# A change to a kernel

A Trainium2 kernel in raw Bass. Each change is traced through the code before it is run; then its result is given, and at the end why.

## The inputs

From the reference program:

~~~python
D_MODEL = 1024
BATCH = 1
SEQ = 512
DEPTH = 1
HEAD_DIM = 64
N_HEADS = 8
N_KV_HEADS = 2
GROUP = N_HEADS // N_KV_HEADS
WINDOW = 128
BLOCK = 128
ATTN_SCALE = HEAD_DIM ** -0.5
ATTN_WIDTH = N_HEADS * HEAD_DIM
KV_WIDTH = N_KV_HEADS * HEAD_DIM
CONV_GROUPS = 8
CONV_WIDTH = CONV_GROUPS * 64
CONV_K = 3
IN_WIDTH = ATTN_WIDTH + 2 * KV_WIDTH + 3 * CONV_WIDTH + 2 * D_MODEL
D_FF = 2816
FFN_CONV_K = 3
NORM_EPS = 1e-5
DEPTH_2 = 2
CHUNK = 64
MIX_WIDTH = D_MODEL
ATT_HEADS = 8
ATT_HEAD_DIM = 64
ATT_WIDTH = ATT_HEADS * ATT_HEAD_DIM
LEFT_CHUNKS = 8
BAND = (LEFT_CHUNKS + 1) * CHUNK
REL_CLIP = 256
RET_HEADS = 4
RET_HEAD_DIM = 128
RET_WIDTH = RET_HEADS * RET_HEAD_DIM
SPLIT_WIDTHS = (ATT_WIDTH, ATT_WIDTH, ATT_WIDTH, ATT_WIDTH,
                RET_WIDTH, RET_WIDTH, RET_WIDTH, RET_WIDTH)
IN_WIDTH_2 = sum(SPLIT_WIDTHS)
EPS = 1e-6
ROPE_BASE = 10000.0
NEG_INF = -1e30
_drawn_inputs = setup_inputs
def setup_inputs(seed=0):
    out = dict(first_inputs(seed))
    for name, value in second_inputs(seed + 1).items():
        if name != "x":
            out[name + "_2"] = value
    return out
def setup_inputs(seed=0):
    import zlib
    import numpy as np
    out = dict(_drawn_inputs(seed))
    spreads = {}
    factors = {'sinks': 7.599, 'ffn_norm': 2.922, 'rel_bias_2': 8.0, 'final_gain_2': 2.867}
    for name, (base, spread) in spreads.items():
        noise = np.random.default_rng([zlib.crc32(name.encode()), seed]).standard_normal(out[name].shape)
        drawn = base * np.exp(spread * noise) if base else spread * noise
        out[name] = __import__('jax').numpy.asarray(drawn.astype(out[name].dtype))
    for name, factor in factors.items():
        out[name] = (out[name] * factor).astype(out[name].dtype)
    return out
~~~

## The kernel

This version passes the check below. Parts that the changes do not touch are left out, as marked.

~~~python
from contextlib import ExitStack
import numpy as np
import concourse.bass as bass
from concourse import mybir
F32 = mybir.dt.float32
F32R = mybir.dt.float32r
I32 = mybir.dt.int32
ALU = mybir.AluOpType
ACT = mybir.ActivationFunctionType
P = 128
SEQ = 512
NB = SEQ // P
D = 1024
KT = D // P
# ... lines 15 to 22 left out
IN1, BRANCH, OUT1, UP, DOWN = 0, 34, 42, 50, 94
# ... lines 24 to 26 left out
IN1_TILES = [0, 1, 2, 3, 4, 5, 6, 7, 10, 11, 14, 15, 8, 9, 12, 13, 16, 17] + list(range(18, 34))
# ... lines 28 to 43 left out
FIRST_UNITS = 4
def main_bank(u):
    if FIRST_UNITS <= u < FIRST_UNITS + 3:
# ... lines 47 to 74 left out
def two_pi_parts(scale):
    rest, parts = 2 * np.pi * scale, []
    for _ in range(5):
# ... lines 78 to 82 left out
def two_blocks_kernel(
    nc, x, mix_norm, w_in, b_in, sinks, conv_w, w_attn_branch, w_conv_branch, w_out, ffn_norm, w_up,
    ffn_conv_w, w_down, final_norm, positions_2, norm_gain_2, w_in_2, w_out_2, rel_bias_2,
    final_gain_2, out,
):
# ... lines 88 to 99 left out
    mean = keep("mean", [P, P], F32)
# ... lines 101 to 103 left out
    raw = keep("raw", [P, 2, 8, 256], F32)
    w_hi = keep("w_hi", [P, 4, 8, P], F32R)
    w_lo = keep("w_lo", [P, 4, 8, P], F32R)
    h = keep("h", [P, KT, SEQ], F32)
    x_hi = keep("x_hi", [P, KT, SEQ], F32R)
    x_lo = keep("x_lo", [P, KT, SEQ], F32R)
# ... lines 110 to 136 left out
    x_rows = at("x_rows", [P, NB, D], F32, 0)
# ... lines 138 to 188 left out
    out_rows = at("out_rows", [P, NB, D], F32, 28)
    gain_row = at("gain_row", [P, D], F32, 76)
    main = [nc.alloc_psum_tensor(f"main{i}", [P, SEQ], F32) for i in range(4)]
    aux = [nc.alloc_psum_tensor(f"aux{i}", [P, SEQ], F32) for i in range(4)]
    all_banks = main + aux
# ... lines 194 to 205 left out
    turned_banks = (aux[2], main[3])
    def spans(steps, blocks):
        at, placed = 0, []
        for t, b in steps:
            width = P * len(blocks(b))
            placed.append((t, b, blocks(b), slice(at, at + width)))
            at += width
        return placed
    rounds1 = [spans(steps, lambda b: list(range(max(b - 1, 0), b + 1))) for steps in ROUNDS1]
    rounds2 = [spans(steps, lambda b: list(range(b + 1))) for steps in ROUNDS2]
    def mixed_tile(tile, steps):
        (t, b), (t_last, b_last) = steps[0], steps[-1]
        if t != t_last:
            return tile[:, t:t_last + 1, b * P:(b + 1) * P]
        return tile[:, t, :].rearrange("p (b s) -> p b s", s=P)[:, b:b_last + 1:max(b_last - b, 1), :]
    def block_of(tile, b):
        return tile[:, b * P:(b + 1) * P]
    def key_rows(head):
        return sum_sq[:, head % 2, 0:STATES * P]
    def states(head):
# ... lines 226 to 232 stand in the diff
    mix_loaded = sem("mix_loaded")
    vec_loaded = sem("vec_loaded")
    raw_loaded = [sem("raw_loaded0"), sem("raw_loaded1")]
    bias_loaded = sem("bias_loaded")
    band_stored = sem("band_stored")
    rel_loaded = sem("rel_loaded")
    const_loaded = sem("const_loaded")
    out_stored = sem("out_stored")
    hi_ready = sem("hi_ready")
# ... lines 242 to 247 stand in the diff
    x_turned = sem("x_turned")
    h_ready = sem("h_ready")
    band_ready = sem("band_ready")
    x_hi_ready = sem("x_hi_ready")
    x_ready = sem("x_ready")
    sq_ready = sem("sq_ready")
    sq_added = sem("sq_added")
    final_added = sem("final_added")
    norm_summed = sem("norm_summed")
    norm_inverted = sem("norm_inverted")
    root_ready = sem("root_ready")
    diagonal_ready = sem("diagonal_ready")
    factor_spread = sem("factor_spread")
    factor_ready = sem("factor_ready")
# ... lines 262 to 330 left out
    class Steps:
# ... lines 332 to 334 left out
        def then(self, instruction):
            self.n += 1
            instruction.then_inc(self.semaphore, 1)
# ... lines 338 to 350 left out
    def tile_rows(w, k0, kn, c0, cn):
        return w[k0 * P:(k0 + kn) * P, c0:c0 + cn].rearrange("(k p) c -> p k c", p=P)
# ... lines 353 to 358 left out
    def raw_unit(u):
        if in_rows(u):
            return raw[:, u // 2 % 2, 4 * (u % 2):4 * (u % 2) + 4, :].rearrange("p r (a c) -> p (r a) c", a=2)
        return raw[:, u // 2 % 2, :, (u % 2) * P:(u % 2 + 1) * P]
    def weight_rows(u, k):
        return [w[:, u % 4, 4 * (k % 2):4 * (k % 2) + 4, :].rearrange("p r c -> p (r c)")
                for w in (w_hi, w_lo)]
# ... lines 366 to 368 left out
    def _(sp):
        def panel(n, first, second):
            if n >= 2:
                sp.wait_ge(lo_ready, 2 * n - 2)
            load(n % 2, first, second)
        def load(slot, first, second):
            sp.dma_start(raw[:, slot, 0:4, :], first).then_inc(raw_loaded[slot], 16)
            sp.dma_start(raw[:, slot, 4:8, :], second).then_inc(raw_loaded[slot], 16)
        def projection(n, w, c0):
            panel(n, tile_rows(w, 0, 4, c0, 256), tile_rows(w, 4, 4, c0, 256))
        def x_chunk(c):
            sp.dma_start(x_rows[:, :, 256 * c:256 * c + 256],
                         x[0, :, 256 * c:256 * c + 256].rearrange("(b p) d -> p b d", p=P))\
                .then_inc(x_loaded[c], 16)
        def small_loads():
            rows = lambda v: v.rearrange("(t p) -> t p", p=P)
            sp.dma_start(vec_rows[C_BIN:C_FFN, :], rows(b_in[0])).then_inc(vec_loaded, 16)
            sp.dma_start(vec_rows[C_FFN:C_FIN, :], rows(ffn_norm[0])).then_inc(vec_loaded, 16)
            sp.dma_start(vec_rows[C_FIN:C_GAIN, :], rows(final_norm)).then_inc(vec_loaded, 16)
            sp.dma_start(vec_rows[C_GAIN:C_FGAIN, :],
                          norm_gain_2.rearrange("l (t p) -> (l t) p", p=P)).then_inc(vec_loaded, 16)
            sp.dma_start(vec_rows[C_FGAIN:C_CONV, :], rows(final_gain_2)).then_inc(vec_loaded, 16)
            sp.dma_start(vec_rows[C_CONV:N_COLS, :],
                          conv_w[0].rearrange("j (t p) -> (j t) p", p=P)).then_inc(vec_loaded, 16)
            sp.dma_start(tap_rows[:], ffn_conv_w[0].rearrange("j (t c) -> (j t) c", c=P)
                          .rearrange("(a p) c -> p a c", a=2)).then_inc(vec_loaded, 16)
            sp.dma_start(sink_cols[:], sinks.to_broadcast((P, 8))).then_inc(vec_loaded, 16)
# ... lines 396 to 405 stand in the diff
        x_chunk(1)
# ... lines 407 to 412 stand in the diff
            projection(i, w_in[0], IN1_TILES[2 * i] * P)
            if i == 6:
                sp.wait_ge(band_ready, 1)
                sp.dma_start(band_rows, band[:]).then_inc(band_stored, 16)
        for i in range(4):
            panel(BRANCH // 2 + i, tile_rows(w_attn_branch[0], 0, 4, 256 * i, 256),
                  tile_rows(w_conv_branch[0], 0, 4, 256 * i, 256))
        for i in range(4):
            projection(OUT1 // 2 + i, w_out[0], 256 * i)
        with sp.Fori(0, FF_PASSES) as i:
            counts = snapped(sp, [4 * i + UP - 2, 4 * i + UP])
            columns = snapped(sp, [256 * i, 256 * i + D_FF])
            for part in range(2):
                halves = [w_up[0][512 * j:512 * j + 512, bass.ds(columns[part], 256)]
                          .rearrange("(k p) c -> p k c", p=P) for j in range(2)]
                sp.wait_ge(lo_ready, counts[part])
                load((UP // 2 + part) % 2, *halves)
        for i in range(11):
            pair = []
            for j in (2 * i, 2 * i + 1):
                half, k = j // 11, 2 * (j % 11)
                rows = tile_rows(w_down[0], k, 2, 512 * half, 512)
                pair.append(rows.rearrange("p k (c n) -> p k c n", c=2))
            n = DOWN // 2 + i
            sp.wait_ge(lo_ready, 2 * n - 2)
            for j in range(2):
                dst = raw[:, n % 2, 4 * j:4 * j + 4, :].rearrange("p (k c) n -> p k (c n)", c=2)
                src = pair[j].rearrange("p k c n -> p k (c n)")
                sp.dma_start(dst, src).then_inc(raw_loaded[n % 2], 16)
        def rows_panel(n, w, pair, column):
            sp.wait_ge(lo_ready, 2 * n - 2)
            for e in range(2):
                sp.dma_start(raw[:, n % 2, 4 * e:4 * e + 4, :].rearrange("p (k r) c -> p k (r c)", k=2),
                             tile_rows(w, 2 * (pair + e), 2, column, 512)).then_inc(raw_loaded[n % 2], 16)
# ... lines 447 to 457 left out
        sp.wait_ge(rotated, 8 * LAYERS)
        sp.dma_start(gain_row[:], final_gain_2.rearrange("(a d) -> a d", a=1).to_broadcast((P, D)))\
            .then_inc(gain_loaded, 16)
        for b in range(NB):
            rows = slice(b * P, (b + 1) * P)
            sp.wait_ge(right_ready, b + 1)
            sp.dma_start(out[0, rows, 512:], out_rows[:, b, 512:]).then_inc(out_stored, 16)
            sp.wait_ge(left_ready, b + 1)
            sp.dma_start(out[0, rows, 0:512], out_rows[:, b, 0:512]).then_inc(out_stored, 16)
        sp.wait_ge(out_stored, 32 * NB)
    @block.tensor
    def _(pe):
        def products(u, bank, rows, right_hi, right_lo, first, last, waits=None):
            for j, r in enumerate(rows):
                if waits:
                    waits(j)
                hi, lo = w_hi[:, u % 4, r, :], w_lo[:, u % 4, r, :]
                pe.matmul(bank, hi, right_hi[j], start=first and j == 0, stop=False)
                pe.matmul(bank, hi, right_lo[j], start=False, stop=False)
                done = pe.matmul(bank, lo, right_hi[j], start=False, stop=last and j == len(rows) - 1)
            return done
        def operands_wait(u):
            pe.wait_ge(lo_ready, u + 1)
            if last_use(u) is not None:
                pe.wait_ge(bank_empty, emptied(last_use(u)))
        def project(u, phase, between=None, hi=x_hi, lo=x_lo, ready=x_ready, wait=False):
            operands_wait(u)
            bank = all_banks[main_bank(u)][:]
            for k in range(KT):
                if wait:
                    pe.wait_ge(ready, KT * phase + k + 1)
                done = products(u, bank, [k], [hi[:, k, :]], [lo[:, k, :]], k == 0, k == KT - 1)
                if k == KT - 1:
                    done.then_inc(unit_done, 1)
                if between:
                    between(k + 1)
        def sum_tokens(column, *squared):
            for b in range(NB):
                for j, tile in enumerate(squared):
                    done = pe.matmul(aux[3][:, column + b:column + b + 1], tile[:, b * P:(b + 1) * P],
                                     mean[:, 0:1], start=j == 0, stop=j == len(squared) - 1)
            return done
        def sum_norm(count, norms=1):
            pe.wait_ge(sq_added, count)
            if norms == 2:
                pe.wait_ge(final_added, KT)
            for which in range(norms):
                done = sum_tokens(NB * which, sum_sq[:, which, :])
            done.then_inc(norm_summed, 1)
# ... lines 507 to 511 left out
        def spread_factor(index):
            pe.wait_ge(diagonal_ready, index + 1)
            if index == 3:
                pe.wait_ge(factor_ready, 3)
            spread_diagonal().then_inc(factor_spread, 1)
# ... lines 517 to 520 left out
        def mix(n, spans, value, turned):
# ... lines 522 to 524 left out
            for step, (t, b, blocks, columns) in enumerate(spans):
                for j, kb in enumerate(blocks):
                    for half in range(2):
                        rows = slice(64 * half, 64 * half + 64)
                        column = columns.start + j * P
                        done = pe.matmul(aux[3][rows, step * P:(step + 1) * P], value(t, kb, half),
# ... lines 531 to 541 left out
        def score(n, spans, queries, keys):
            for t, b, blocks, columns in spans:
                query = queries[:, t, b * P:(b + 1) * P]
                key = keys(t)[:, blocks[0] * P:(blocks[-1] + 1) * P]
                for half in range(2):
                    if n >= 1 and columns.start == 0:
                        pe.wait_ge(peaked, 2 * n - 1 + half)
                    rows = slice(64 * half, 64 * half + 64)
                    done = pe.matmul(aux[half][:, columns], query[rows], key[rows], start=True, stop=True)
                    if columns == spans[-1][3]:
                        done.then_inc(scored, 1)
        def attention_slot(r, first, rounds, queries, keys, value, soft, turned):
            if 2 <= r < len(rounds) + 2:
                turn(first + r - 2, r - 2, rounds[r - 2], soft)
            if r < len(rounds):
# ... lines 557 to 567 stand in the diff
        def turn_x(k):
            pe.wait_ge(x_loaded[k // 2], 16)
            if k == 3:
                pe.wait_ge(cols_ready, 1)
            if k >= 4:
                pe.wait_ge(h_ready, k - 3)
            for b in range(NB):
# ... lines 575 to 596 stand in the diff
        pe.transpose(aux[0][:, 0:N_COLS], vec_rows[:], ident[0:N_COLS, 0:N_COLS])
        for a in range(2):
            done = pe.transpose(aux[0][:, 128 + 66 * a:194 + 66 * a], tap_rows[:, a, :],
                                ident[0:66, 0:66])
        done.then_inc(vec_turned, 1)
        for u, k in ((0, 6), (1, 6), (0, 7), (1, 7), (2, 6), (2, 7), (3, 6), (3, 7)):
            first_products(u, k)
        def slot1(r):
            if r == 0:
                pe.wait_ge(v_ready, 1)
            if r == 2:
                pe.wait_ge(bank_empty, emptied(ATT1 - 1))
            attention_slot(r, 0, rounds1, q1, lambda t: k_twice[:, t // 2, :],
                           lambda t, kb, half: v_rows[:, kb, t // 2, :], soft1, turned1)
        sum_norm(KT)
        pe.wait_ge(cols_ready, 2)
        for u in range(IN1 + FIRST_UNITS, BRANCH):
            def between(k, u=u):
                if k == 4 and u == 5:
                    spread_factor(0)
                if k == 4 and ATT1 <= u < ATT1 + len(ROUNDS1) + 3:
                    slot1(u - ATT1)
            project(u, 0, between)
            if u == 8:
                pe.wait_ge(biased, 6)
                turn_v()
        for u in range(BRANCH, OUT1):
            operands_wait(u)
            if u == BRANCH:
                pe.wait_ge(attn_ready, 4)
                pe.wait_ge(conv_ready, 4)
                pe.wait_ge(mixed_read, len(ROUNDS1))
            products(u, main[u % 4][:], range(4), [attn_hi[:, k, :] for k in range(4)],
                     [attn_lo[:, k, :] for k in range(4)], True, True)
            products(u, aux[u % 4][:], range(4, 8), [conv_hi[:, k, :] for k in range(4)],
                     [conv_lo[:, k, :] for k in range(4)], True, True).then_inc(unit_done, 1)
# ... lines 633 to 643 stand in the diff
            for part in range(4):
                u = UP + part
                pe.wait_ge(lo_ready, weights[part])
                pe.wait_ge(bank_empty, banks[part])
                products(u, main[u % 4][:], range(KT), [x_hi[:, k, :] for k in range(KT)],
                         [x_lo[:, k, :] for k in range(KT)], True, True).then_inc(unit_done, 1)
        for u in range(DOWN, IN2):
            panel, c = divmod(u - DOWN, 2)
            pe.wait_ge(lo_ready, u + 1)
            for j in (2 * panel, 2 * panel + 1):
                half, k = j // 11, 2 * (j % 11)
                if half == 1 and k == 0 and c == 0:
                    pe.wait_ge(bank_empty, emptied(DOWN - 1))
                pe.wait_ge(g_ready, k + 2)
                for ch in range(2):
                    bank = (main if half else aux)[2 * c + ch][:]
                    done = products(u, bank, [4 * (j % 2) + ch, 4 * (j % 2) + 2 + ch],
# ... lines 661 to 669 left out
        for layer in range(LAYERS):
# ... lines 671 to 740 left out
            def value_products(u, b, k):
                bank = main[b][:]
                hi, lo = weight_rows(u, k)
                x, rest = [t[:, k, b * P:(b + 1) * P] for t in (x_hi, x_lo)]
                pe.matmul(bank, x, hi, start=k == 0, stop=False)
                pe.matmul(bank, rest, hi, start=False, stop=False)
                return pe.matmul(bank, x, lo, start=False, stop=k == KT - 1)
            for i in range(VALUE_UNITS):
                u, pair = u0 + i, (2 * (i % 4), 2 * (i % 4) + 1)
                pe.wait_ge(lo_ready, u + 1)
                whole = i % 4 in (0, 3)
                for k in pair:
                    if i < 4:
                        pe.wait_ge(x_ready, KT * (2 + layer) + (k + 1 if layer else 4 if k < 4 else 8))
# ... lines 755 to 757 left out
                if whole:
                    for b in range(NB):
                        if i % 4 == 0:
                            pe.wait_ge(bank_empty, emptied(u - 4 + b))
                        for k in pair:
# ... lines 763 to 766 left out
                if i == 1:
                    sum_norm((3 + layer) * KT, 2 - layer)
                if i == 3:
                    spread_factor(2 + 2 * layer)
                if i == 5 and layer == 0:
                    spread_factor(3)
                if layer == LAYERS - 1 and i >= TURN_H:
                    turn_h(i - TURN_H)
            for i in range(VALUE_UNITS, 32):
                u = u0 + i
                def between(k, i=i):
                    if 8 * i + k in ATT2_SLOTS:
                        slot2(ATT2_SLOTS.index(8 * i + k))
                    if k % 4 == 0 and 2 * i + k // 4 - 1 >= 43:
                        ret_slot(2 * i + k // 4 - 1 - 43)
                project(u, 2 + layer, between)
                if layer == LAYERS - 1 and TURN_H <= i < TURN_H + KT:
                    turn_h(i - TURN_H)
            if layer < LAYERS - 1:
                for u in (u0 + 32, u0 + 33):
                    operands_wait(u)
                    for k in range(KT - 1):
                        if u == u0 + 32:
                            pe.wait_ge(y_ready, KT * layer + k + 1)
                        products(u, main[u % 4][:], [k], [y_hi[:, k, :]], [y_lo[:, k, :]], k == 0, False)
# ... lines 792 to 794 left out
                for u in (u0 + 32, u0 + 33):
                    products(u, main[u % 4][:], [KT - 1], [y_hi[:, KT - 1, :]], [y_lo[:, KT - 1, :]],
                             False, True).then_inc(unit_done, 1)
                for i in range(2, 8):
                    project(u0 + 32 + i, layer, hi=y_hi, lo=y_lo)
        def row_products(v, b, k):
            u, bank = ROWS + v, (main if v < 4 else aux)[b][:]
            hi, lo = weight_rows(u, k)
            y, rest = [t[:, k, b * P:(b + 1) * P] for t in (y_hi, y_lo)]
            pe.matmul(bank, y, hi, start=k == 0, stop=False)
            pe.matmul(bank, rest, hi, start=False, stop=False)
            return pe.matmul(bank, y, lo, start=False, stop=k == KT - 1)
        for v in range(6):
            pe.wait_ge(lo_ready, ROWS + v + 1)
# ... lines 809 to 818 left out
        pe.wait_ge(lo_ready, UNITS)
# ... lines 820 to 824 left out
    def _(act):
        steps = Steps(act, scalar_step)
# ... lines 827 to 830 left out
        act.wait_ge(ident_ready, 1)
        preload(ACT.Copy)
        def split(u, loaded=None, done=None):
# ... lines 834 to 836 left out
            act.wait_ge(raw_loaded[n % 2], 32 * (n // 2 + 1) - 16 if loaded is None else loaded)
            if u >= 4:
                act.wait_ge(unit_done, u - 3 if done is None else done)
            act.activation(w_hi[:, u % 4, :, :], raw_unit(u), ACT.Copy).then_inc(hi_ready, 1)
        def input_tile(n, k, gain):
            act.activation(x_hi[:, k, :], h[:, k, :], ACT.Copy, scale=gain).then_inc(x_hi_ready, 1)
# ... lines 843 to 857 left out
        def spread(index, target):
            act.wait_ge(factor_spread, index + 1)
            act.activation(target, aux[3][:], ACT.Copy).then_inc(factor_ready, 1)
        def exps(n, r, spans, soft, sinks=False):
            for half in range(2):
                act.wait_ge(peak_ready, 2 * n + half + 1)
                for step, (t, b, blocks, columns) in enumerate(spans):
                    which = (slice(None), n % 2, half, slice(step, step + 1))
# ... lines 866 to 868 left out
                    block = soft(r, half)[:, columns]
                    done = act.activation(block, block, ACT.Exp, bias=neg_peak[which],
                                          accum_out=total[which])
                done.then_inc(exp_ready, 1)
        def copy_turned(n, spans, turned):
            if n >= 2:
                act.wait_ge(mixed, n - 1)
            width = spans[-1][3].stop
            for half in range(2):
                act.wait_ge(probs_turned, 2 * n + half + 1)
                done = act.activation(turned[:, half, 0:width], turned_banks[half][:, 0:width], ACT.Copy)
            done.then_inc(turned_ready, 1)
        def attention_slot(r, first, rounds, soft, turned, sinks):
            if 2 <= r < len(rounds) + 2:
# ... lines 883 to 893 stand in the diff
                .then_inc(x_hi_ready, 1)
        def square_x(k):
            act.wait_ge(h_ready, k + 1)
# ... lines 897 to 912 stand in the diff
        act.wait_ge(cols_ready, 2)
        split(4)
        split(5)
        norm_root(0, 1)
        split(6)
        split(7)
        spread(0, factor[:])
        def slot1(r):
            attention_slot(r, 0, rounds1, soft1, turned1, True)
        def attn_round(t):
            act.wait_ge(mixed_read, 2 * t + 2)
            act.activation(attn_hi[:, t, :], q1[:, t, :], ACT.Copy).then_inc(attn_hi_ready, 1)
        for u in range(IN1, BRANCH):
            tile = IN1_TILES[u]
# ... lines 927 to 929 left out
            if u >= FIRST_UNITS:
                split(u + 4)
            bias = cols[:, C_BIN + tile:C_BIN + tile + 1]
            if u < 6:
                act.wait_ge(bank_empty, u + 1)
                row = q1[:, u, :] if u < 4 else k_raw[:] if u == 4 else v_raw[:]
                if u == 4:
                    steps.then(act.activation(row, row, ACT.Identity, bias=bias))
                    steps.settle()
                    for g in range(2):
                        for half in range(2):
                            done = act.activation(k_twice[64 * half:64 * half + 64, g, :],
                                                  k_raw[64 * g:64 * g + 64, :], ACT.Copy)
# ... lines 943 to 945 left out
            if u == 9:
                act.wait_ge(v_turned, 1)
                turned_v = aux[3][:].rearrange("p (b g d) -> p b g d", b=NB, g=2)
                act.activation(v_rows[:], turned_v, ACT.Copy).then_inc(v_ready, 1)
# ... lines 950 to 953 left out
            if u in (11, 12, 17, 18):
                t = (11, 12, 17, 18).index(u)
                act.wait_ge(conv_made, t + 1)
                act.activation(conv_hi[:, t, :], conv_f[:], ACT.Copy).then_inc(conv_hi_ready, 1)
# ... lines 958 to 967 left out
        for u in range(BRANCH, OUT1):
# ... lines 969 to 974 left out
            act.activation(merged_hi[:, m, :], gates[:, m, :], ACT.Copy).then_inc(merged_hi_ready, 1)
        for u in range(OUT1, UP):
# ... lines 977 to 986 left out
        def finish_value(part, k, count):
            act.wait_ge(g_made, count)
            act.activation(g_hi[:, bass.ds(k, 1), :].rearrange("p k s -> p (k s)"), val_y[:, part, :],
                           ACT.Copy).then_inc(g_hi_ready, 1)
        def feed_forward(i, first):
            units = snapped(act, [4 * i + UP + j for j in range(5)])
            panels = snapped(act, [32 * i + 32 * ((UP + 4 + 2 * j) // 4 + 1) - 16 for j in range(2)])
# ... lines 994 to 998 left out
            steps.then(act.activation(last_taps[:], pass_taps(slice(2, 3), i), ACT.Copy))
            for part in range(4):
                u = UP + part
# ... lines 1002 to 1010 left out
                act.activation((gate_y if part < 2 else val_y)[:, part % 2, :],
                               up_in[:, part % 2, 2:SEQ + 2], ACT.Copy,
# ... lines 1013 to 1028 left out
        for u in range(DOWN, IN2):
# ... lines 1030 to 1037 left out
            if panel in (5, 10):
                n0 = (0 if panel == 5 else 4) + 2 * c
                for n in (n0, n0 + 1):
                    k = DOWN_ORDER[n]
                    act.wait_ge(bank_empty, DOWN + n + 1)
                    act.activation(x_hi[:, k, :], h[:, k, :], ACT.Copy, scale=gg[:, k:k + 1])\
                        .then_inc(x_hi_ready, 1)
# ... lines 1045 to 1048 left out
        for layer in range(LAYERS):
# ... lines 1050 to 1052 left out
            def ret_slot(r, layer=layer):
                head, phase = divmod(r, 4)
                n = 4 * layer + head
                if phase >= 1 and head < RET_HEADS:
                    act.wait_ge(ret_state_made, STATES * n + phase)
                    act.activation(block_of(states(head), phase - 1), aux[1][:, 0:P], ACT.Copy)\
# ... lines 1059 to 1069 left out
                if phase == 0 and head >= 2:
                    act.wait_ge(ret_turned, n - 1)
                    act.activation(rq[:, head - 2, :], aux[3][:], ACT.Copy).then_inc(ret_normed, 1)
# ... lines 1073 to 1086 left out
            for i in range(32):
                u = u0 + i
                if i == 3:
                    act.wait_ge(root_ready, 3 + layer)
                    for b in range(NB):
# ... lines 1092 to 1095 left out
                        act.activation(v2[:, b, :], main[b][:], ACT.Copy,
                                       scale=r_tok[:, 1 - layer, b:b + 1]).then_inc(bank_empty, 1)
                slot(2 * i)
                if 17 <= i < 25:
# ... lines 1100 to 1103 left out
                    act.activation(swapped(n)[0:64, :], straight(n)[64:128, :], ACT.Copy)
                    act.activation(swapped(n)[64:128, :], straight(n)[0:64, :], ACT.Copy)\
                        .then_inc(swap_ready, 1)
                slot(2 * i + 1)
                if layer == LAYERS - 1 and TURN_H <= i < TURN_H + KT:
                    k = i - TURN_H
                    act.wait_ge(h_turned, k + 1)
                    act.activation(h[:, k, :], aux[k % 2][:], ACT.Copy).then_inc(h_copied, 1)
# ... lines 1112 to 1127 left out
                if i >= 25:
                    t = i - 25
                    act.wait_ge(y_made, 8 * layer + t + 1)
                    act.activation(y_hi[:, t, :], gate2[:, (u - 1) % 4, :], ACT.Copy)\
                        .then_inc(y_hi_ready, 1)
            act.wait_ge(y_made, 8 * layer + 8)
            act.activation(y_hi[:, 7, :], gate2[:, (u0 + 31) % 4, :], ACT.Copy).then_inc(y_hi_ready, 1)
# ... lines 1135 to 1149 left out
        for b in range(NB):
            act.wait_ge(left_added, b + 1)
            steps.settle()
            steps.then(square_rows(0, b))
        for b in range(NB):
# ... lines 1155 to 1164 left out
            act.activation(out_rows[:, b, 0:512], out_rows[:, b, 0:512], ACT.Copy,
                           scale=r_tok[:, 0, b:b + 1]).then_inc(left_ready, 1)
    @block.vector
    def _(dve):
        steps = Steps(dve, vector_step)
        def split(u, rounded=None, done=None):
# ... lines 1171 to 1173 left out
            dve.wait_ge(hi_ready, u + 1 if rounded is None else rounded)
            if u >= 4:
                dve.wait_ge(unit_done, u - 3 if done is None else done)
            dve.tensor_tensor(w_lo[:, u % 4, :, :], raw_unit(u),
                              w_hi[:, u % 4, :, :].bitcast(F32), ALU.subtract).then_inc(lo_ready, 1)
        def input_rest(n, k, gain):
            dve.wait_ge(x_hi_ready, n + 1)
            dve.scalar_tensor_tensor(x_lo[:, k, :], h[:, k, :], gain, x_hi[:, k, :].bitcast(F32),
                                     ALU.mult, ALU.subtract).then_inc(x_ready, 1)
        def invert_norm(index, eps, two=False):
            dve.wait_ge(norm_summed, index + 1)
            steps.then(dve.tensor_scalar(r_tok[:, 0, :], aux[3][:, 0:NB], eps, None, ALU.add))
            steps.settle()
            if two:
                steps.then(dve.scalar_tensor_tensor(r_tok[:, 1, :], r_tok[:, 0, :], EPS2,
                                                    aux[3][:, NB:2 * NB], ALU.mult, ALU.add))
                steps.settle()
            norms = slice(0, 2 if two else 1)
            dve.reciprocal(r_tok[:, norms, :], r_tok[:, norms, :]).then_inc(norm_inverted, 1)
        def make_diagonal(which, ready=diagonal_ready):
            for b in range(NB):
                steps.then(dve.tensor_scalar(diag_hi[:, b, :], ident[:], r_tok[:, which, b:b + 1], None,
# ... lines 1196 to 1207 left out
        def soften(n, r, spans, table, scale, start, soft):
# ... lines 1209 to 1217 left out
            for half in range(2):
                dve.wait_ge(peaked, 2 * n + half + 1)
                steps_of = slice(0, len(spans))
# ... lines 1221 to 1224 left out
            mixed_rows = aux[3][:, 0:P * target.shape[1]].rearrange("p (e s) -> p e s", s=P)
            dve.tensor_copy(target, mixed_rows).then_inc(mixed_read, 1)
        def normalise(n, r, spans, soft, with_sink):
            for half in range(2):
                dve.wait_ge(exp_ready, 2 * n + half + 1)
            which = (slice(None), n % 2, slice(None), slice(0, len(spans)))
            if with_sink:
                steps.then(dve.tensor_tensor(total[which], total[which], sink_exp[which], ALU.add))
                steps.settle()
            steps.then(dve.reciprocal(share[which], total[which]))
            steps.settle()
            for half in range(2):
                for step, (t, b, blocks, columns) in enumerate(spans):
                    block = soft(r, half)[:, columns]
                    done = dve.tensor_scalar(block, block, share[:, n % 2, half, step:step + 1], None, ALU.mult)
# ... lines 1240 to 1251 stand in the diff
                                     x_hi[:, k, :].bitcast(F32), ALU.mult, ALU.subtract)\
                .then_inc(x_ready, 1)
        def keep_x(k):
# ... lines 1255 to 1273 stand in the diff
        steps.settle()
        dve.tensor_tensor(gg[:], cols[:, C_FIN:C_FIN + KT], cols[:, C_GAIN:C_GAIN + KT], ALU.mult)\
            .then_inc(cols_ready, 1)
        split(4)
        split(5)
        invert_norm(0, EPS1)
        dve.wait_ge(root_ready, 1)
        make_diagonal(0)
        split(6)
        split(7)
        dve.wait_ge(bias_loaded, 16)
        dve.tensor_copy(band[:, 0:383], bias_rows[:, 129:512])
        dve.tensor_copy(band[:, 383:BAND], bias_rows[:, 512:513].to_broadcast((16, 256)))
        dve.memset(band[:, BAND:BAND + 1], 0.0).then_inc(band_ready, 1)
# ... lines 1288 to 1299 left out
        def convolve(t, slot):
# ... lines 1301 to 1306 left out
            else:
                dve.wait_ge(ident_ready, 2)
            steps.then(dve.scalar_tensor_tensor(conv_in[:, 2:], cc[:, slot, :], bias_c, cx[:, slot, :],
                                                ALU.add, ALU.mult))
            steps.settle()
            steps.then(dve.tensor_scalar(conv_f[:], conv_in[:, 2:], tap(2), None, ALU.mult))
            for j in (1, 0):
                steps.settle()
                steps.then(dve.scalar_tensor_tensor(conv_f[:], conv_in[:, j:SEQ + j], tap(j), conv_f[:],
# ... lines 1316 to 1324 left out
        for u in range(IN1, BRANCH):
# ... lines 1326 to 1332 left out
            if u >= FIRST_UNITS:
# ... lines 1334 to 1345 left out
        for u in range(BRANCH, OUT1):
# ... lines 1347 to 1349 left out
            steps.then(dve.tensor_tensor(gates[:, m, :], main[u % 4][:], gates[:, m, :], ALU.mult))
# ... lines 1351 to 1362 left out
        for u in range(OUT1, UP):
# ... lines 1364 to 1366 left out
            add_residual(u, m, main[u % 4][:])
            if m >= 1:
                input_rest(KT + m - 1, m - 1, cols[:, C_FFN + m - 1:C_FFN + m])
        dve.wait_ge(bank_empty, UP)
# ... lines 1371 to 1374 left out
        def convolve_ff(part, bank, tile, pair):
# ... lines 1376 to 1379 left out
            steps.then(dve.scalar_tensor_tensor(target, up_in[:, part % 2, 1:SEQ + 1], tap(1), target,
# ... lines 1381 to 1384 left out
            if part >= 2:
                dve.wait_ge(up_made, tile)
                dve.wait_ge(silu_ready, pair)
# ... lines 1388 to 1394 left out
        def feed_forward(i, first):
            units = snapped(dve, [4 * i + UP + j for j in range(9)])
# ... lines 1397 to 1400 left out
            for part in range(4):
                u = UP + part
                dve.wait_ge(unit_done, units[part + 1])
                if first and part == 0:
                    split(u + 4)
                    dve.wait_ge(factor_ready, 2)
                    dve.wait_ge(ident_ready, 3)
# ... lines 1408 to 1414 left out
                if part == 0:
                    if not first:
                        dve.wait_ge(up_made, tiles[1])
                    steps.then(dve.tensor_copy(early_taps[:], pass_taps(slice(0, 2), i)))
# ... lines 1419 to 1425 left out
        convolve_ff(3, DOWN, DOWN - UP, FT)
        gated_rest(2, FT - 2, FT - 1)
        gated_rest(3, FT - 1, FT)
        def take_turns(coarse):
            steps.settle()
            steps.then(dve.tensor_scalar(turns_f[:], angle[:], 1.0 / (2 * np.pi * coarse), None, ALU.mult))
            steps.settle()
            steps.then(dve.tensor_copy(turns_i[:], turns_f[:]))
            steps.settle()
            steps.then(dve.tensor_copy(turns_f[:], turns_i[:]))
            for part in two_pi_parts(coarse):
                steps.settle()
                steps.then(dve.scalar_tensor_tensor(angle[:], turns_f[:], -part, angle[:],
                                                    ALU.mult, ALU.add))
        def rotary_step(step):
            if step == 0:
                dve.wait_ge(pos_loaded, 16)
                dve.wait_ge(const_loaded, 16)
                steps.then(dve.tensor_copy(angle[:], turns_i[:]))
                steps.settle()
                steps.then(dve.tensor_scalar(angle[:], angle[:], consts[:, 0:1], None, ALU.mult))
            elif step < 4:
                take_turns((2.0 ** 18, 2.0 ** 9, 1.0)[step - 1])
            else:
                steps.settle()
                steps.then(dve.tensor_scalar(angle[:], angle[:], float(np.float32(3.1415925)),
# ... lines 1452 to 1455 left out
                steps.then(dve.tensor_scalar(turns_f[:], angle[:], -1.0, None, ALU.mult))
                steps.settle()
                steps.then(dve.tensor_tensor(turns_f[:], turns_f[:], angle[:], ALU.max))
# ... lines 1459 to 1470 left out
        for u in range(DOWN, IN2):
# ... lines 1472 to 1477 left out
            if panel in (5, 10):
                for ch in range(2):
                    n = (0 if panel == 5 else 4) + 2 * c + ch
                    add_residual(u, DOWN_ORDER[n], (aux if panel == 5 else main)[2 * c + ch][:])
# ... lines 1482 to 1494 left out
        for layer in range(LAYERS):
# ... lines 1496 to 1508 left out
            def ret_slot(r, layer=layer):
# ... lines 1510 to 1527 left out
                if phase == 1 and head >= 1:
                    dve.wait_ge(ret_squared, n)
                    steps.then(dve.tensor_scalar(r_tok[:, 0, :], r_tok[:, 0, :], 1.0 / RET_DIM, EPS2,
# ... lines 1531 to 1562 left out
            for i in range(32):
# ... lines 1564 to 1568 left out
                if i == 7:
                    for b in range(NB):
# ... lines 1571 to 1574 left out
                        dve.tensor_scalar(rv[:, b, :], main[b][:], r_tok[:, 1 - layer, b:b + 1], None,
                                          ALU.mult).then_inc(bank_empty, 1)
                dve.wait_ge(unit_done, u + 1)
                if i < VALUE_UNITS:
                    pass
# ... lines 1580 to 1607 left out
                if layer == 0 and 6 <= i < 14:
                    k = i - 6
                    if k == 0:
                        dve.wait_ge(factor_ready, 4)
                        dve.wait_ge(x_ready, 3 * KT)
# ... lines 1613 to 1623 left out
            if layer < LAYERS - 1:
                for i in range(8):
# ... lines 1626 to 1628 left out
                    add_residual(u, i, main[u % 4][:])
# ... lines 1630 to 1633 left out
        def add_rows(half, b):
            bank = (aux if half else main)[b][:].rearrange("p (k c) -> p k c", c=P)
# ... lines 1636 to 1644 left out
            add_rows(0, b).then_inc(left_added, 1)
            dve.wait_ge(left_added, b + 1)
            dve.tensor_tensor(wide(out_rows[:, b, 0:512]), h_rows(0, b), wide(gain_row[:, 0:512]), ALU.mult)\
                .then_inc(left_gained, 1)
        for b in range(NB):
            dve.wait_ge(rows_done, b + 1)
            add_rows(1, b).then_inc(right_added, 1)
            dve.wait_ge(right_squared, b + 1)
            steps.then(dve.scalar_tensor_tensor(r_tok[:, 0, b:b + 1], row_sums[:, 0, b:b + 1], EPS2,
                                                row_sums[:, 1, b:b + 1], ALU.add, ALU.add))
            steps.settle()
            dve.reciprocal(r_tok[:, 0, b:b + 1], r_tok[:, 0, b:b + 1]).then_inc(row_inverted, 1)
            dve.wait_ge(row_root, b + 1)
            dve.scalar_tensor_tensor(wide(out_rows[:, b, 512:]), h_rows(1, b), r_tok[:, 0, b:b + 1],
                                     wide(gain_row[:, 512:]), ALU.mult, ALU.mult).then_inc(right_ready, 1)
# ... lines 1660 to 1667 stand in the diff
        pool.affine_select(out=ident[:], in_=ident[:], compare_op=ALU.not_equal, fill=1.0, base=0,
                           pattern=[[-1, P]], channel_multiplier=1).then_inc(ident_ready, 1)
        steps.then(pool.affine_select(out=window[:], in_=window[:], compare_op=ALU.is_gt, fill=MASKED,
                                      base=0, pattern=[[1, 256]], channel_multiplier=-1))
        steps.settle()
        steps.then(pool.affine_select(out=window[:], in_=window[:], compare_op=ALU.is_ge, fill=MASKED,
                                      base=P, pattern=[[-1, 256]], channel_multiplier=1))
        steps.settle()
        pool.memset(conv_in[:, 0:2], 0.0).then_inc(ident_ready, 1)
        def gather(n0, norms_read):
            for k in range(KT):
                tile = squares[:, k % 2, :]
                pool.wait_ge(sq_ready, n0 + k + 1)
                if k == 0:
                    if norms_read:
# ... lines 1683 to 1691 left out
        pool.wait_ge(unit_done, UP)
        pool.memset(up_in[:, :, 0:2], 0.0).then_inc(ident_ready, 1)
        gather(2 * KT, 2)
        for layer in range(LAYERS):
            pool.wait_ge(rel_loaded, 16 * (layer + 1))
            pool.memset(rel[0:64, :, 0:64], MASKED).then_inc(masked, 1)
            for n in range(8 * layer, 8 * layer + 8):
# ... lines 1699 to 1701 left out
                steps.then(pool.tensor_tensor(swapped(n), swapped(n), sin_t[:], ALU.mult))
# ... lines 1703 to 1710 left out
_INS = ["x", "mix_norm", "w_in", "b_in", "sinks", "conv_w", "w_attn_branch", "w_conv_branch", "w_out",
# ... lines 1712 to 1732 left out
~~~

## The check

Each version is built for the chip and then run in the instruction-level simulator with its race detector on. The run must end, and the outputs must be finite and agree with the reference within bounds. A version can fail by a data race, a semaphore race, a deadlock, NaN or inf, wrong values, a read of memory that it has not written, or a refusal by the build. The simulator fills memory that was never written with NaN and refuses most reads of bytes that still belong to an earlier tile.

## Change 1, to the kernel above

~~~diff
--- before.py
+++ after.py
@@ -226,7 +226,7 @@
         return squares[:, head % 2, 0:STATES * P]
     def sem(name):
         return nc.alloc_semaphore(name)
-    half_loaded = [sem("half_loaded0"), sem("half_loaded1")]
+    piece_loaded = [[sem(f"piece_loaded{i}{j}") for j in range(2)] for i in range(2)]
     half_hi = sem("half_hi")
     half_lo = sem("half_lo")
     x_loaded = [sem(f"x_loaded{i}") for i in range(4)]
@@ -242,6 +242,7 @@
     lo_ready = sem("lo_ready")
     unit_done = sem("unit_done")
     bank_empty = sem("bank_empty")
+    mean_ready = sem("mean_ready")
     ident_ready = sem("ident_ready")
     vec_turned = sem("vec_turned")
     cols_ready = sem("cols_ready")
@@ -396,10 +397,12 @@
             sp.dma_start(bias_rows[:], rel_bias_2.rearrange("l h r -> (l h) r")).then_inc(bias_loaded, 16)
             sp.dma_start(consts[:], constants[:, RET_HEADS * SEQ:])\
                 .then_inc(const_loaded, 16)
-        def first_panel(i, half):
-            rows = tile_rows(w_in[0], 4 * half, 4, IN1_TILES[2 * i] * P, 256)
-            sp.dma_start(raw[:, i, 4 * half:4 * half + 4, :], rows)\
-                .then_inc(raw_loaded[i] if half else half_loaded[i], 16)
+        FIRST_PIECES = ((0, 2), (2, 2), (4, 4))
+        def first_panel(i, piece):
+            k, n = FIRST_PIECES[piece]
+            rows = tile_rows(w_in[0], k, n, IN1_TILES[2 * i] * P, 256)
+            sp.dma_start(raw[:, i, k:k + n, :], rows)\
+                .then_inc(piece_loaded[i][piece] if piece < 2 else raw_loaded[i], 16)
         x_chunk(0)
         first_panel(0, 0)
         first_panel(1, 0)
@@ -407,6 +410,8 @@
         first_panel(0, 1)
         first_panel(1, 1)
         x_chunk(2)
+        first_panel(0, 2)
+        first_panel(1, 2)
         x_chunk(3)
         small_loads()
         for i in range(2, 17):
@@ -557,11 +562,13 @@
                 score(first + r, rounds[r], queries, keys)
             if 3 <= r < len(rounds) + 3:
                 mix(first + r - 3, rounds[r - 3], value, turned(r - 3))
-        pe.wait_ge(ident_ready, 1)
+        pe.wait_ge(mean_ready, 1)
         def warm_up(times):
             for _ in range(times):
                 pe.transpose(main[3][:, 0:P], ident[:], ident[:])
-        warm_up(3)
+        for _ in range(5):
+            pe.matmul(main[3][:, 0:P], mean[:], mean[:], start=True, stop=True)
+        pe.wait_ge(ident_ready, 1)
         pe.wait_ge(mix_loaded, 16)
         pe.transpose(aux[3][:, 0:KT], vec_rows[0:KT, :], ident[0:KT, 0:KT]).then_inc(vec_turned, 1)
         warm_up(5)
@@ -575,22 +582,38 @@
                 done = pe.transpose(aux[k % 4][:, b * P:(b + 1) * P], x_rows[:, b, k * P:(k + 1) * P],
                                     ident[:])
             done.then_inc(x_turned, 1)
+        def first_step(u):
+            hi, lo = w_hi[:, u % 4, 0, :], w_lo[:, u % 4, 0, :]
+            pe.wait_ge(x_hi_ready, 1)
+            pe.wait_ge(half_hi, u + 1)
+            pe.matmul(main[u][:], hi, x_hi[:, 0, :], start=True, stop=False)
+            yield
+            pe.wait_ge(x_ready, 1)
+            pe.matmul(main[u][:], hi, x_lo[:, 0, :], start=False, stop=False)
+            yield
+            pe.wait_ge(half_lo, u + 1)
+            pe.matmul(main[u][:], lo, x_hi[:, 0, :], start=False, stop=False)
+            yield
         def first_products(u, k):
             pe.wait_ge(x_ready, k + 1)
-            if k == 0:
-                pe.wait_ge(half_lo, u + 1)
+            if k == 2:
+                pe.wait_ge(half_lo, FIRST_UNITS + u + 1)
             if k == 4:
                 pe.wait_ge(lo_ready, u + 1)
-            done = products(u, main[u][:], [k], [x_hi[:, k, :]], [x_lo[:, k, :]], k == 0, k == KT - 1)
+            done = products(u, main[u][:], [k], [x_hi[:, k, :]], [x_lo[:, k, :]], False, k == KT - 1)
             if k == KT - 1:
                 done.then_inc(unit_done, 1)
         turn_x(0)
         turn_x(1)
-        warm_up(12)
-        for k in range(KT - 2):
+        warm_up(7)
+        for pair in ((0, 1), (2, 3)):
+            for _ in zip(*[first_step(u) for u in pair]):
+                pass
+        turn_x(2)
+        for k in range(1, KT - 2):
             for u in range(FIRST_UNITS):
                 first_products(u, k)
-                if u == (3 if k == 0 else 1):
+                if u == 1:
                     turn_x(k + 2)
         pe.wait_ge(vec_loaded, 16 * 8)
         pe.wait_ge(h_ready, 5)
@@ -633,11 +656,12 @@
         for u in range(OUT1, UP):
             project(u, 0, hi=merged_hi, lo=merged_lo, ready=merged_ready, wait=u == OUT1)
         for u in range(UP, UP + 4):
-            project(u, 1, wait=u == UP)
-            if u == UP:
-                sum_norm(2 * KT)
-            if u == UP + 1:
-                spread_factor(1)
+            def between(k, u=u):
+                if k == 2 and u == UP + 1:
+                    sum_norm(2 * KT)
+                if k == 2 and u == UP + 2:
+                    spread_factor(1)
+            project(u, 1, between, wait=u == UP)
         with pe.Fori(1, FF_PASSES) as i:
             weights = snapped(pe, [4 * i + UP + part + 1 for part in range(4)])
             banks = snapped(pe, [4 * i + UP + part - 3 for part in range(4)])
@@ -883,11 +907,11 @@
                 copy_turned(first + r - 2, rounds[r - 2], turned(r - 2))
             if r < len(rounds):
                 exps(first + r, r, rounds[r], soft, sinks)
-        def split_half(u, half):
-            act.wait_ge(raw_loaded[u // 2] if half else half_loaded[u // 2], 16)
-            rows = slice(4 * half, 4 * half + 4)
+        def split_piece(u, piece):
+            act.wait_ge(raw_loaded[u // 2] if piece == 2 else piece_loaded[u // 2][piece], 16)
+            rows = (slice(0, 2), slice(2, 4), slice(4, 8))[piece]
             act.activation(w_hi[:, u, rows, :], raw[:, u // 2, rows, (u % 2) * P:(u % 2 + 1) * P],
-                           ACT.Copy).then_inc(hi_ready if half else half_hi, 1)
+                           ACT.Copy).then_inc(hi_ready if piece == 2 else half_hi, 1)
         def round_x(k):
             act.wait_ge(x_turned, k + 1)
             act.activation(x_hi[:, k, :], aux[k % 4][:], ACT.Copy, scale=cols[:, C_MIX + k:C_MIX + k + 1])\
@@ -897,16 +921,18 @@
             square(k, k)
         act.wait_ge(cols_ready, 1)
         round_x(0)
-        split_half(0, 0)
-        split_half(1, 0)
+        split_piece(0, 0)
+        split_piece(1, 0)
         round_x(1)
-        split_half(2, 0)
-        split_half(3, 0)
+        split_piece(2, 0)
+        split_piece(3, 0)
+        for u in range(FIRST_UNITS):
+            split_piece(u, 1)
         for k in range(2, KT):
             round_x(k)
-            if k in (2, 3):
-                split_half(2 * k - 4, 1)
-                split_half(2 * k - 3, 1)
+            if k in (3, 4):
+                split_piece(2 * k - 6, 2)
+                split_piece(2 * k - 5, 2)
             square_x(k - 2)
         square_x(KT - 2)
         square_x(KT - 1)
@@ -1240,12 +1266,12 @@
                 done.then_inc(probs_ready, 1)
         dve.wait_ge(vec_turned, 1)
         dve.tensor_copy(cols[:, C_MIX:C_MIX + KT], aux[3][:, 0:KT]).then_inc(cols_ready, 1)
-        def split_half(u, half):
-            dve.wait_ge(hi_ready if half else half_hi, u + 1)
-            rows = slice(4 * half, 4 * half + 4)
+        def split_piece(u, piece):
+            dve.wait_ge(hi_ready if piece == 2 else half_hi, u + 1 + FIRST_UNITS * (piece == 1))
+            rows = (slice(0, 2), slice(2, 4), slice(4, 8))[piece]
             dve.tensor_tensor(w_lo[:, u, rows, :], raw[:, u // 2, rows, (u % 2) * P:(u % 2 + 1) * P],
                               w_hi[:, u, rows, :].bitcast(F32), ALU.subtract)\
-                .then_inc(lo_ready if half else half_lo, 1)
+                .then_inc(lo_ready if piece == 2 else half_lo, 1)
         def rest_x(k):
             dve.wait_ge(x_hi_ready, k + 1)
             dve.scalar_tensor_tensor(x_lo[:, k, :], aux[k % 4][:], cols[:, C_MIX + k:C_MIX + k + 1],
@@ -1255,19 +1281,21 @@
             dve.tensor_copy(h[:, k, :], aux[k % 4][:]).then_inc(h_ready, 1)
         dve.wait_ge(cols_ready, 1)
         rest_x(0)
-        split_half(0, 0)
-        split_half(1, 0)
-        split_half(2, 0)
-        split_half(3, 0)
+        for u in range(FIRST_UNITS):
+            split_piece(u, 0)
         rest_x(1)
+        for u in range(FIRST_UNITS):
+            split_piece(u, 1)
         keep_x(0)
+        rest_x(2)
         keep_x(1)
-        for k in range(2, KT):
+        for k in range(3, KT):
             rest_x(k)
-            keep_x(k)
-            if k in (2, 3):
-                split_half(2 * k - 4, 1)
-                split_half(2 * k - 3, 1)
+            keep_x(k - 1)
+            if k in (3, 4):
+                split_piece(2 * k - 6, 2)
+                split_piece(2 * k - 5, 2)
+        keep_x(KT - 1)
         dve.wait_ge(vec_turned, 2)
         steps.then(dve.tensor_copy(cols[:, KT:], aux[0][:, KT:N_COLS]))
         steps.then(dve.tensor_copy(taps[:], aux[0][:, 128:260]))
@@ -1660,8 +1688,8 @@
     @block.gpsimd
     def _(pool):
         steps = Steps(pool, pool_step)
+        pool.memset(mean[:], 1.0 / D).then_inc(mean_ready, 1)
         steps.then(pool.memset(ident[:], 0.0))
-        steps.then(pool.memset(mean[:], 1.0 / D))
         steps.then(pool.memset(ones[:].bitcast(F32), 1.0))
         steps.then(pool.memset(window[:], 0.0))
         steps.settle()
~~~

### Trace

1. Hunks in order.
 - Semaphores: `half_loaded` (2) becomes `piece_loaded[i][j]` (4), and `mean_ready` is new.
 - SP: each first panel is loaded as three pieces of `raw[:, i]`, rows 0:2, 2:4 and 4:8. Pieces 0 and 1 for both panels come before `x_chunk(2)`, piece 2 after it.
 - PE start: waits `mean_ready`, does five `mean` matmuls into `main[3]`, then waits `ident_ready`.
 - PE body: k=0 products become `first_step` generators, `turn_x(2)` moves, the loop starts at k=1, and `warm_up(12)` becomes 7.
 - PE at UP: `sum_norm(2 * KT)` and `spread_factor(1)` move into `between`.
 - ACT: `split_piece` order and counts on `half_hi`/`hi_ready`.
 - DVE: `split_piece`, `rest_x`, `keep_x` order.
 - Pool: the `mean` memset goes first, outside `steps`.

2. DMA counts. `FIRST_PIECES` rows are (0,2), (2,2), (4,4), covering 0 to 7 once, with destination `raw[:, i, k:k + n, :]` of matching shape. `raw_loaded[i]` still gets one 16. Unit 4 is panel 2 and waits 32*(2//2+1)-16 = 48 on `raw_loaded[0]`: 16+32 = 48. Each `piece_loaded` semaphore gets exactly one 16, and its wait is 16, so no other DMA can fill it.

3. Can panel 2 overwrite `raw[:, 0]` too early? It waits `lo_ready` 2, which comes from `split_piece(0, 2)` and `(1, 2)` on DVE. DVE's pieces 0 and 1 precede them on a queue that the Trainium skill's PSUM page calls strict FIFO. The ACT reads precede the DVE ones through `half_hi` and `hi_ready`. Panel 3 waits `lo_ready` 4 for units 2 and 3.

4. Split counters. ACT posts `half_hi` 1..4 for piece 0 of units 0..3, then 5..8 for piece 1. DVE waits `u + 1 + FIRST_UNITS * (piece == 1)`: 1..4, then 5..8. DVE posts `half_lo` in the same order. Piece 2 gives `hi_ready` and `lo_ready` 1,2 at k=3 and 3,4 at k=4. One engine increments each semaphore, so the counts map to a single operation.

5. Weights read by PE. k=0 uses row 0: hi after `half_hi` u+1, lo after `half_lo` u+1. k=1 uses row 1, in piece 0, covered by that `half_lo` wait. k=2 waits `half_lo` 4+u+1, rows 2:4; k=3 uses the same piece. k=4 waits `lo_ready` u+1, rows 4:8, covering k=5,6,7. No row is read before its write.

6. Does `zip` lose a matmul? Each generator yields three times, after its three matmuls. Round 3 advances both to the third yield; the fourth `next` ends the first generator, and nothing follows the third yield in the second. All 12 matmuls are emitted. Row 0 sets `start=True` on `main[u]`; later ones pass `False` for first, and k=7 stops. Pairs use different banks. Warm-ups in `main[3]` all precede `first_step(3)`, whose start clears the bank's bits and overwrites.

7. Transposes. `turn_x` is called for 0, 1, 2, then k+2 for k=1..5, i.e. 3..7: all eight once and in order. `turn_x(4)` reuses `aux[0]` and waits `h_ready` 1; `turn_x(7)` reuses `aux[3]` and waits `h_ready` 4. DVE order is rest 0, rest 1, keep 0, rest 2, keep 1, rest 3, keep 2, ..., rest 7, keep 6, keep 7. Each keep k follows rest k, and rest k follows `round_x(k)` through `x_hi_ready`, so `h_ready` k+1 means all readers of that bank finished. The vector-row transposes into `aux[0]` wait `h_ready` 5, which is after keep 4. No two engines use a bank unordered here.

8. Can the delayed keeps form a cycle?
 - ACT runs `round_x(2)`, needing `x_turned` 3; PE reaches `turn_x(2)` after the k=0 steps, which need only piece 0 and x tile 0.
 - ACT `square_x(0)` needs `h_ready` 1, posted before DVE's rest 2.
 - At k=3 ACT does `round_x(3)` (turned after `first_products(1, 1)`, `x_ready` 2), pieces 2 of units 0,1, then `square_x(1)` needing `h_ready` 2: keep 1 precedes rest 3 on DVE.
 - At k=4 `square_x(2)` needs keep 2, which follows rest 3.
 - PE at k=4 needs `lo_ready` 3 for unit 2: DVE at k=4 needs `round_x(4)`, from `turn_x(4)`, issued at PE k=2.
 - `turn_x(7)` at PE k=5 needs keep 3, run at DVE k=4.
 - At ACT k=7, `square_x(5)` needs keep 5, after rest 6; `square_x(6)` after the loop needs keep 6, after rest 7 and `round_x(7)`.
 Every wait looks backwards.

9. `mean` is F32 [P, P] in SBUF; both operands are fp32 and the 128-column output fits a bank. Its memset posts `mean_ready` on completion, and PE waits for it before any `mean` read, including later `sum_tokens`. Is `mean` unordered for another engine now that it left `steps`? The only printed readers are on PE. `ident`, `ones` and `window` remain under `steps.settle()`, whose count follows `then`. Readers in omitted lines cannot be checked.

10. UP phase. `between(2)` runs in unit 51 for `sum_norm` and in unit 52 for `spread_factor(1)`. Both sit inside open accumulation in `main[3]` and `main[0]` while writing `aux[3]`, so no start bit clears a partial sum. Who depends on them? DVE part 0 waits `unit_done` UP+1 and `split(u + 4)`, itself needing `unit_done` UP+1, then `factor_ready` 2. PE posts UP+1 at the end of unit 50. The sum needs `sq_added` 16 from the OUT1 phase.
 PE before the spread needs weights 51 and 52 and the banks last used by 47 and 48, all served in the OUT1 phase. Exact inversion lines (1371 to 1374) are left out; anything waiting for unit 50 or 51 to finish is still served before the spread, as unit 51 completes before `between` runs in unit 52. `aux[3]` passes from sum to DVE read to spread through `norm_summed` and `diagonal_ready`.

11. Semaphore total grows by three; the full count is not printed. Values are unchanged: each unit accumulates the same 24 products, and only their interleaving between units changes. The riskiest new access is row 2's weight read in `first_products`, closed by `pe.wait_ge(half_lo, FIRST_UNITS + u + 1)`; next is bank reuse under delayed keeps, closed by the `h_ready` wait in `turn_x`. No fault is found, so a pass is the forecast, with residual doubt in the omitted normalisation lines.

Verdict before the run: it passes the check (chance of passing: 91 in 100).

### Result

The version passed the check. It also gave the right result on a Trainium2 chip.

## Why change 1 passed

A near version failed with a semaphore race:

~~~text
SemaphoreRace: Activation (I-5917) waits for semaphore $100 half_loaded0 >= 16, which can be met by SP (I-135) (incremented it to 16) and also by SP (I-138) (incremented it to 32): on hardware the wait may pass after either.
~~~

From that version to this one:

~~~diff
--- before.py
+++ after.py
@@ -227,5 +227,5 @@
     def sem(name):
         return nc.alloc_semaphore(name)
-    half_loaded = [sem("half_loaded0"), sem("half_loaded1")]
+    piece_loaded = [[sem(f"piece_loaded{i}{j}") for j in range(2)] for i in range(2)]
     half_hi = sem("half_hi")
     half_lo = sem("half_lo")
@@ -403,5 +403,5 @@
             rows = tile_rows(w_in[0], k, n, IN1_TILES[2 * i] * P, 256)
             sp.dma_start(raw[:, i, k:k + n, :], rows)\
-                .then_inc(half_loaded[i] if piece < 2 else raw_loaded[i], 16)
+                .then_inc(piece_loaded[i][piece] if piece < 2 else raw_loaded[i], 16)
         x_chunk(0)
         first_panel(0, 0)
@@ -909,5 +909,5 @@
                 exps(first + r, r, rounds[r], soft, sinks)
         def split_piece(u, piece):
-            act.wait_ge(raw_loaded[u // 2] if piece == 2 else half_loaded[u // 2], 16 if piece != 1 else 32)
+            act.wait_ge(raw_loaded[u // 2] if piece == 2 else piece_loaded[u // 2][piece], 16)
             rows = (slice(0, 2), slice(2, 4), slice(4, 8))[piece]
             act.activation(w_hi[:, u, rows, :], raw[:, u // 2, rows, (u % 2) * P:(u % 2 + 1) * P],
~~~

The easiest place to break was the hand-over of the first panel's pieces from SP to ACT. `first_panel(0, 0)` and `first_panel(0, 1)` are issued with no wait between them, so both loads can be in flight. The line that keeps this right is `.then_inc(piece_loaded[i][piece] if piece < 2 else raw_loaded[i], 16)`, matched by a wait for 16 on `piece_loaded[u // 2][piece]`. Each such semaphore has one DMA and one target value.

The near version put both pieces on `half_loaded[i]`, with waits of 16 and 32. Its message says that Activation's wait for `half_loaded0 >= 16` can be met by SP I-135 (to 16) and by SP I-138 (to 32). These are likely the loads of pieces 0 and 1 of panel 0. The message supplies the checker's rule. The Trainium skill's DMA page gives the chip's reason: a DMA's 16 increments come from engines that finish independently, so early increments of a second DMA can fill the first one's count. ACT could then round rows of `raw` not yet landed; that harm was not run on a chip.

The kernel before the change was protected because `half_loaded[i]` received only one DMA.

The trace in hindsight. The forecast was right. Step 2 decided it: one 16 per `piece_loaded` semaphore, waited for at 16, which is exactly what the near version lacked. Recounted and sound: 16+32 = 48 on `raw_loaded[0]`; `half_hi` 1..4 then 5..8; `turn_x` 0 to 7 once each; keep 3 at DVE k=4 for `turn_x(7)`; 24 products per unit; three more semaphores. Steps 9 and 10 rested partly on left-out lines: other readers of `mean`, and the norm lines before the feed-forward loop. Step 11 could not total the semaphores. The pass settles those doubts for the checker and the build, and the right result on the chip agrees with it for the run made.

To carry over. When a load is cut into more DMAs that may be in flight together, count the DMAs on each completion semaphore: a wait at an intermediate multiple of 16 on a shared semaphore does not identify which piece landed. Then check that each consumer waits on the semaphore of its own piece, for the total of a shared one, or on a signal from an engine that did, as DVE does here through `half_hi` and `hi_ready`.
